# A change to a kernel

A Trainium2 kernel in Tile. Each change is traced through the code before it is run; then its result is given, and at the end why.

## The inputs

From the reference program:

~~~python
D_MODEL = 1024
BATCH = 1
SEQ = 1024
DEPTH = 1
DEC_BATCH = 1
DEC_SEQ = 32
PAST_LEN = 1024
CHUNK = 64
N_HEADS = 8
HEAD_DIM = 64
D_ATTN = N_HEADS * HEAD_DIM
D_CONV = D_MODEL // 2
CONV_WIDTH = 31
D_FF = ((8 * D_MODEL // 3 + 255) // 256) * 256
Q_BLOCK = 128
RMS_EPS = 1e-6
LN_EPS = 1e-5
NEG = -1e30
D_IN = 2 * D_CONV + 3 * D_ATTN + N_HEADS + 2 * D_MODEL
kernel_name = "hybrid_conformer_fox_stream_step"
_drawn_inputs = setup_inputs
def setup_inputs(seed: int = 0) -> dict:
    key = jax.random.key(seed)
    ks = jax.random.split(key, 24)
    L = DEPTH
    def nrm(k, shape, scale):
        return jax.random.normal(k, shape, jnp.float32) * scale
    return {
        "x_prompt": nrm(ks[0], (BATCH, SEQ, D_MODEL), 1.0),
        "x_sample": nrm(ks[1], (DEC_BATCH, DEC_SEQ, D_MODEL), 1.0),
        "cache_k": nrm(ks[2], (L, DEC_BATCH, PAST_LEN, N_HEADS, HEAD_DIM), 1.0),
        "cache_v": nrm(ks[3], (L, DEC_BATCH, PAST_LEN, N_HEADS, HEAD_DIM), 1.0),
        "cache_logf": jax.nn.log_sigmoid(nrm(ks[4], (L, DEC_BATCH, PAST_LEN, N_HEADS), 1.0) + 3.0),
        "state_conv": nrm(ks[5], (L, DEC_BATCH, CONV_WIDTH - 1, D_CONV), 1.0),
        "norm_mix_g": 1.0 + nrm(ks[6], (L, D_MODEL), 0.02),
        "w_in": nrm(ks[7], (L, D_MODEL, D_IN), D_MODEL ** -0.5),
        "b_f": jax.random.uniform(ks[8], (L, N_HEADS), jnp.float32, 1.0, 5.0),
        "w_dw": nrm(ks[9], (L, CONV_WIDTH, D_CONV), CONV_WIDTH ** -0.5),
        "b_dw": nrm(ks[10], (L, D_CONV), 0.02),
        "ln_g": 1.0 + nrm(ks[11], (L, D_CONV), 0.02),
        "ln_b": nrm(ks[12], (L, D_CONV), 0.02),
        "w_conv_pw": nrm(ks[13], (L, D_CONV, D_MODEL), D_CONV ** -0.5),
        "w_attn_o": nrm(ks[14], (L, D_ATTN, D_MODEL), D_ATTN ** -0.5),
        "w_out": nrm(ks[15], (L, D_MODEL, D_MODEL), D_MODEL ** -0.5),
        "norm_ffn_g": 1.0 + nrm(ks[16], (L, D_MODEL), 0.02),
        "w_gate": nrm(ks[17], (L, D_MODEL, D_FF), D_MODEL ** -0.5),
        "w_up": nrm(ks[18], (L, D_MODEL, D_FF), D_MODEL ** -0.5),
        "w_down": nrm(ks[19], (L, D_FF, D_MODEL), D_FF ** -0.5),
        "final_norm_g": 1.0 + nrm(ks[20], (D_MODEL,), 0.02),
    }
def setup_inputs(seed=0):
    import zlib
    import numpy as np
    out = dict(_drawn_inputs(seed))
    spreads = {}
    factors = {'cache_logf': 3.483,
     'b_dw': 4.112,
     'ln_g': 6.708,
     'ln_b': 8.0,
     'norm_ffn_g': 4.089,
     'final_norm_g': 2.942}
    for name, (base, spread) in spreads.items():
        noise = np.random.default_rng([zlib.crc32(name.encode()), seed]).standard_normal(out[name].shape)
        drawn = base * np.exp(spread * noise) if base else spread * noise
        out[name] = __import__('jax').numpy.asarray(drawn.astype(out[name].dtype))
    for name, factor in factors.items():
        out[name] = (out[name] * factor).astype(out[name].dtype)
    return out
~~~

## The kernel

This version passes the check below. Parts that the changes do not touch are left out, as marked.

~~~python
from collections import deque
from contextlib import ExitStack
import concourse.bass as bass
import concourse.tile as tile
from concourse import mybir
from concourse.masks import make_identity
F32 = mybir.dt.float32
FR = mybir.dt.float32r
AF = mybir.ActivationFunctionType
ALU = mybir.AluOpType
PSUM = bass.MemoryType.PSUM
DRAM = bass.MemoryType.DRAM
# ... lines 13 to 17 left out
CH = T // NCH
TT = (128, 128, 96)
KD = 8
H = 8
DC = 512
NFF = 22
W_Q, W_K, W_V, W_F, W_GC, W_GA = 1024, 1536, 2048, 2560, 2568, 3592
# ... lines 25 to 43 left out
A_SUMS = {1: ((0, 0), (1, 1), ALU.add), 2: ((1, 0), (1, 1), ALU.add), 3: ((0, 0),), 4: ((1, 1),),
          5: ((0, 0), (0, 1), ALU.add), 6: ((1, 0), (0, 0), ALU.subtract), 7: ((0, 1), (1, 1), ALU.subtract)}
B_SUMS = {1: ((0, 0), (1, 1), ALU.add), 2: ((0, 0),), 3: ((0, 1), (1, 1), ALU.subtract),
          4: ((1, 0), (0, 0), ALU.subtract), 5: ((1, 1),), 6: ((0, 0), (0, 1), ALU.add), 7: ((1, 0), (1, 1), ALU.add)}
# ... lines 48 to 53 left out
def f32(ap):
    return ap.bitcast(F32)
# ... lines 56 to 77 left out
        self.gen, self.at, self.alive = gen, 0.0, True
# ... lines 79 to 88 left out
class Stream:
# ... lines 90 to 92 left out
    def step(self):
        try:
            if self.ahead:
                with self.tc.high_priority(self.ahead):
# ... lines 97 to 101 left out
    def tick(self):
        self.credit += self.rate
        while self.alive and self.credit >= 1.0:
            self.credit -= 1.0
            self.step()
class Builder:
    def __init__(self, ctx, tc, I, O):
        self.tc, self.nc, self.I, self.O = tc, tc.nc, I, O
        pool = lambda **kw: ctx.enter_context(tc.tile_pool(**kw))
# ... lines 111 to 116 left out
        pool = lambda **kw: self.phase.enter_context(tc.tile_pool(**kw))
        self.up = pool(name="units", bufs=N_U)
# ... lines 119 to 137 left out
    def raw_tile(self, k):
        return self.rawp.tile([P, KD, P], F32, tag="raw", name=self.name("raw"))[:, 0:k, :]
    def w_tile(self, s, k):
        return self.wtp.tile([P, KD, P], FR, tag="w", name=self.name(s))[:, 0:k, :]
# ... lines 142 to 164 left out
    def run_threads(self):
        while any(t.run(self.plan.pe) for t in self.threads):
            self.threads = [t for t in self.threads if t.alive]
    def drain_threads(self):
        while self.threads:
# ... lines 170 to 173 left out
    def task(self, fn, delay=2):
        self.tasks.append((self.clock + delay, fn))
    def drain_tasks(self):
        while self.tasks:
            self.tasks.popleft()[1]()
    def drain_one(self, s):
        while s.alive:
            s.step()
    def drain(self, s):
        while s.alive:
            self.tick()
    def split(self, src, hi, lo, lo_engine=None, hi_engine=None):
        nc = self.nc
        if hi_engine is None:
            nc.scalar.copy(hi, src)
        else:
            hi_engine.tensor_copy(hi, src)
        (lo_engine or nc.gpsimd).tensor_tensor(lo, src, f32(hi), ALU.subtract)
# ... lines 192 to 218 left out
        self.col, at = {}, 0
# ... lines 220 to 225 left out
    def row_load(self, nm, engine):
        n = self.col[nm][1]
        self.rows[nm] = self.C(s="row")[:, 0:P]
        engine.dma_start(self.rows[nm][0:n], self.I[nm].rearrange("o (k p) -> (o k) p", p=P))
    def late_loads(self):
        nc, I = self.nc, self.I
# ... lines 232 to 243 left out
    def constants(self):
        nc, I = self.nc, self.I
# ... lines 246 to 260 left out
        for _ in range(WARM):
            self.transpose(t[:, 0:P], self.ident, P)
    def vectors(self, names):
        nc = self.nc
        t = self.pst()
        for nm in names:
            o, n = self.col[nm]
            self.transpose(t[:, o:o + n], self.rows.pop(nm)[0:n], n)
        o, e = self.col[names[0]][0], sum(self.col[names[-1]])
        nc.vector.tensor_copy(self.vec[:, o:e], t[:, o:e])
    def late_constants(self):
# ... lines 272 to 274 left out
        at = self.col["ln_b"][0]
# ... lines 276 to 289 left out
        nc.scalar.copy(wf[:, :, 0:H], self.wfr)
        nc.vector.tensor_tensor(wf[:, :, H:2 * H], self.wfr, f32(wf[:, :, 0:H]), ALU.subtract)
# ... lines 292 to 295 left out
    def jobs(self):
        I = self.I
        w_in = I["w_in"][0].rearrange("(k p) n -> p k n", p=P)
        L = []
        win = lambda o: L.append((w_in[:, :, o:o + P], KD))
# ... lines 301 to 304 left out
        gates = [(s, j) for s in range(2) for j in range(8)]
        self.early, self.late = gates[:16 - LATE], gates[16 - LATE:]
        gate = lambda s, j: win((W_GC, W_GA)[s] + P * j)
        for s, j in self.early:
            gate(s, j)
# ... lines 310 to 313 left out
        for s, j in self.late:
            gate(s, j)
        w = I["w_conv_pw"][0].rearrange("(k p) n -> p k n", p=P)
        for j in range(8):
            L.append((w[:, :, P * j:P * j + P], 4))
        w = self.wo = I["w_attn_o"][0].rearrange("(k p) n -> p k n", p=P)
        for j in range(2):
            L.append((w[:, :, P * j:P * j + P], 4))
        self.L = L
        self.raw, self.w = {}, {}
        self.at = 0
    def w_load(self, i, unit=False):
        if i < len(self.L) and i not in self.raw:
            src, k = self.L[i]
            r = self.U([k, P], s="raw") if unit else self.raw_tile(k)
            self.nc.sync.dma_start(r, src)
            self.raw[i] = r
    def w_split(self, i, unit=False, lo_engine=None, hi_engine=None):
# ... lines 332 to 335 left out
        if unit:
            hi, lo = self.U([k, P], FR, "whi"), self.U([k, P], FR, "wlo")
        else:
            hi, lo = self.w_tile("whi", k), self.w_tile("wlo", k)
        with self.tc.high_priority(300):
            self.split(self.raw[i], hi, lo, lo_engine or self.w_engine, hi_engine)
        self.plan.on_act(self.plan.pe, 1.0)
        self.w[i] = (hi, lo)
    def products(self, ps, w, rhs, c, ks, n=CH, cols=None):
        nc = self.nc
        hi, lo = w
        m, total = 0, 3 * len(ks)
        for k in ks:
            xh, xl = rhs(k, c)
            for a, b in ((hi, xh), (hi, xl), (lo, xh)):
                lhs = a[:, k, :] if cols is None else a[:, cols, :]
                nc.tensor.matmul(ps[:, :n], lhs, b, start=(m == 0), stop=(m == total - 1))
                m += 1
                if m % 4 == 0:
                    self.tick()
    def dense(self, rhs, evac, unit_next=False):
# ... lines 357 to 362 left out
        for c in range(NCH):
            ps = self.psd()
            self.products(ps, self.w[i], rhs, c, range(self.L[i][1]))
            evac(c, ps[:, :CH])
        del self.w[i], self.raw[i]
    def dense_group(self, n, rhs, evacs, before=lambda c: None):
# ... lines 369 to 375 left out
        for c in range(NCH):
            before(c)
            for i in range(i0, i0 + n):
                ps = self.psd()
                self.products(ps, self.w[i], rhs, c, ks)
                evacs[i - i0](c, ps[:, :CH])
        for i in range(i0, i0 + n):
            del self.w[i], self.raw[i]
    def load_x(self, c, after=lambda r: None):
        nc, I = self.nc, self.I
        tiles = []
        for r, n in enumerate(TT):
# ... lines 388 to 393 left out
            tiles.append(x)
            after(r)
        return tiles
    def x_stats(self, c, xs):
# ... lines 398 to 400 left out
        for r, n in enumerate(TT):
# ... lines 402 to 412 left out
        for r, n in enumerate(TT):
# ... lines 414 to 416 left out
        for r, n in enumerate(TT):
# ... lines 418 to 427 left out
    def x_transposed(self, c, k, xs, t=None):
        t = t or self.x_bank(k)
        for r, n in enumerate(TT):
            self.transpose(t[:, P * r:P * r + n], xs[r][:n, P * k:P * k + P], n)
        return t[:, :CH]
    def x_feature(self, c, k, xs):
# ... lines 434 to 436 left out
        raw = self.C(s="xT")
        nc.scalar.copy(raw, t)
        nc.sync.dma_start(self.xT[k, :, CH * c:CH * c + CH], raw)
        yield
        yield from self.normed(c, k, raw, nc.vector if k % 2 == 0 else nc.gpsimd)
    def normed(self, c, k, x, lo_engine):
        xf = self.C(s="xf")
        self.nc.vector.scalar_tensor_tensor(xf, x, self.g("norm_mix_g", k), self.rbc[c], op0=ALU.mult, op1=ALU.mult)
        hi, lo = self.C(FR, "xh"), self.C(FR, "xl")
        self.nc.scalar.copy(hi, xf)
        yield
        lo_engine.tensor_tensor(lo, xf, f32(hi), ALU.subtract)
        self.xn[k, c] = (hi, lo)
    def x_scaled(self, c, k, xs, t):
# ... lines 451 to 454 left out
        hi, lo = self.C(FR, "xh"), self.C(FR, "xl")
        g = self.g("norm_mix_g", k)
        nc.scalar.activation(hi, t, AF.Copy, scale=g)
        raw = self.C(s="xT")
        nc.scalar.copy(raw, t)
        nc.vector.scalar_tensor_tensor(lo, raw, g, f32(hi), op0=ALU.mult, op1=ALU.subtract)
        self.xn[k, c] = (hi, lo)
        nc.sync.dma_start(self.xT[k, :, CH * c:CH * c + CH], raw)
    def first_products(self, xs):
# ... lines 464 to 467 left out
        def products(i, k):
            hi, lo = self.w[i]
            xh, xl = self.xn[k, 0]
            for m, (a, b) in enumerate(((hi, xh), (lo, xh), (hi, xl))):
                nc.tensor.matmul(ps[i][:, :CH], a[:, k, :], b, start=(k + m == 0), stop=(k == 7 and m == 2))
        def step(c, n=1):
            for _ in range(n):
                next(stats[c], None)
        step(0)
        for i in range(2):
            self.w[i] = self.U([KD, P], FR, "whi"), self.U([KD, P], FR, "wlo")
        def split_half(i, s, *engines):
            self.split(*(x[:, 4 * s:4 * s + 4, :] for x in (self.raw[i],) + self.w[i]), *engines)
# ... lines 481 to 483 left out
        for r, n in enumerate(TT):
# ... lines 485 to 494 left out
        for k in range(KD):
# ... lines 496 to 501 left out
            products(0, k)
            if k + 5 < KD:
                next(features[k + 5])
            if k >= LAG:
                products(1, k - LAG)
# ... lines 507 to 512 left out
        for k in range(KD - LAG, KD):
            products(1, k)
# ... lines 515 to 523 left out
    def first_chunks(self, xs):
        for c in range(NCH):
            st = None
            if c + 1 < NCH:
                st = Stream(self.prep(c + 1, xs[c + 1]), PREP_RATES[c], credit=(-5, 0)[c])
                self.streams.append(st)
            if c == 1:
                for k in range(KD):
                    del self.xn[k, 0]
                re = Stream(self.rescale(0), RESCALE_RATE, credit=-10)
                self.streams.append(re)
            if c == 1:
                ps = [self.psd(), self.psd()]
                for k in range(KD):
                    while (k, c) not in self.xn:
                        pst.step()
                    xh, xl = self.xn[k, c]
                    for i in range(2):
                        hi, lo = self.w[i]
                        for m, (a, b) in enumerate(((hi, xh), (hi, xl), (lo, xh))):
# ... lines 544 to 548 left out
            for i in range((2, 2, 0)[c], 4):
                ps = self.psd()
                self.products(ps, self.w[i], self.rx, c, range(KD))
# ... lines 552 to 578 left out
    def prep(self, c, xs):
        for _ in self.stats[c]:
# ... lines 581 to 589 left out
    def glu(self, t, c, ps, is_gate, scale=None):
# ... lines 591 to 606 left out
        cu, sg = self.cu[t], self.sg.pop((t, c))
# ... lines 608 to 612 left out
        if n < CH:
# ... lines 614 to 616 left out
            nc.scalar.copy(self.cut[:, t, :], cu[:, NP:NP + HIST])
            self.cu_done[t] = True
    def new_history(self):
        nc = self.nc
        for src, dst in ((lambda t: self.cut[:, t, :], self.O["conv_prompt"]),
                         (lambda t: self.cus[:, t, NS:], self.O["conv_sample"])):
            ps = self.pst()
            for t in range(4):
                self.transpose(ps[0:HIST, P * t:P * t + P], src(t), P)
            o = self.U([DC], s="hist")
            nc.scalar.copy(o[0:HIST], ps[0:HIST, 0:DC])
# ... lines 628 to 640 left out
    def conv(self):
        nc = self.nc
        for t in range(4):
            while not self.cu_done.get(t):
# ... lines 645 to 660 left out
    def norm_conv(self):
# ... lines 662 to 709 left out
        del a, b
        yield plan.pe + 2.0
        for t in range(4):
# ... lines 713 to 725 left out
            nc.vector.scalar_tensor_tensor(lo, acc[t], 0.5, f32(hi), op0=ALU.mult, op1=ALU.subtract)
            plan.on_dve(plan.on_act(plan.pe, 1.1), 1.3)
            for i, x in enumerate((hi, lo)):
# ... lines 729 to 731 left out
    def forget_products(self):
        nc, I = self.nc, self.I
# ... lines 734 to 736 left out
        for c in range(NCH):
# ... lines 738 to 745 left out
            nc.scalar.copy(fs[0:16, CH * c:CH * c + CH], ps[0:16, :CH])
    def forget(self):
# ... lines 748 to 754 left out
        ws = self.U([9, 16 + 4 * H], s="ws")
        ft = ws[:, :, 0:16]
# ... lines 757 to 759 left out
        x, a, b, e = (ws[:, :, 16 + H * i:16 + H * i + H] for i in range(4))
# ... lines 761 to 780 left out
        for _ in range(3):
# ... lines 782 to 786 left out
        tot, pre = (self.C()[:, 0:136].rearrange("p (t h) -> p t h", h=H) for _ in range(2))
# ... lines 788 to 810 left out
    def evac_v(self, p, c, ps):
# ... lines 812 to 814 left out
        nc.scalar.copy(self.vf[p][:, CH * c:CH * c + CH], ps)
        if c < NCH - 1:
            return
        vf = self.vf.pop(p)
        vt = self.U([8, P], s="vt")
        v = self.v[p] = [self.U([8, P], FR, "v") for _ in range(2)]
        def part(s):
# ... lines 822 to 825 left out
            nc.scalar.copy(vt[:, ts, :], t.rearrange("p (a b) -> p a b", b=P))
            for hh in range(2):
                src = vt[:, ts, 64 * hh:64 * hh + 64]
                nc.vector.tensor_copy(v[hh][:, ts, 0:64], src)
                nc.gpsimd.tensor_tensor(v[hh][:, ts, 64:128], src, f32(v[hh][:, ts, 0:64]), ALU.subtract)
            if s:
                nc.sync.dma_start(self.vout[:, :, P * p:P * p + P], vt)
        def sample():
            t = self.pst()
            self.transpose(t[0:NS, 0:P], vf[:, NP:T], P)
            nc.scalar.copy(self.vs[0:NS, P * p:P * p + P], t[0:NS, 0:P])
# ... lines 837 to 839 left out
    def evac_k(self, p, c, ps):
        nc = self.nc
        if c == 0:
            self.kf[p] = self.U([T], s="kf")
            self.k[p] = [self.U([NP], FR, "k") for _ in range(2)]
# ... lines 845 to 847 left out
        nc.scalar.copy(kf[:, CH * c:CH * c + CH], ps)
        for hh in range(2):
# ... lines 850 to 852 left out
            nc.gpsimd.tensor_tensor(k[b, cs], kf[a, cs], f32(k[a, cs]), ALU.subtract)
        if c < NCH - 1:
            return
        kf = self.kf.pop(p)
        nc.vector.tensor_copy(self.ksf[:, p, :], kf[:, NP:T])
        kt = self.U([8, P], s="kt")
        def part(s):
# ... lines 860 to 862 left out
            nc.scalar.copy(kt[:, 4 * s:4 * s + 4, :], t.rearrange("p (a b) -> p a b", b=P))
            if s:
                nc.sync.dma_start(self.kout[:, :, P * p:P * p + P], kt)
        def sample():
# ... lines 867 to 869 left out
            nc.scalar.copy(o[0:NS, 0:P], t[0:NS, 0:P])
# ... lines 871 to 875 left out
    def evac_q(self, p, c, ps):
        nc = self.nc
        n = min(CH, NP - CH * c)
        hi, lo = self.C(FR, "qh"), self.C(FR, "ql")
        nc.scalar.activation(hi, ps, AF.Copy, scale=-0.125)
        nc.vector.scalar_tensor_tensor(lo, ps, -0.125, f32(hi), op0=ALU.mult, op1=ALU.subtract)
        for i, x in enumerate((hi, lo)):
# ... lines 883 to 887 left out
    def q_load(self, p, hh, half):
        q = self.U([2, 512], FR, "q")
        src = self.qd[p, :, 64 * hh:64 * hh + 64, 512 * half:512 * half + 512].rearrange("a p n -> p a n")
        for d in range(2):
            self.nc.sync.dma_start(f32(q[64 * d:64 * d + 64]), src)
        return q
    def attention(self):
# ... lines 895 to 906 left out
        def bias(n):
# ... lines 908 to 910 left out
            nc.vector.tensor_scalar(cr[:, 0:nk], ck[:, 0:nk], ck[:, nk - 256:nk - 255], None, op0=ALU.subtract)
# ... lines 912 to 915 left out
        def scores(n, b):
# ... lines 917 to 924 left out
            for j, o in enumerate(range(0, nk, cut)):
# ... lines 926 to 928 left out
            mx, z = self.S([P, 1]), self.S([P, 1])
# ... lines 930 to 934 left out
            nc.vector.tensor_tensor_reduce(lk, s, ck, 1.0, 3e38, ALU.add, ALU.min, mx)
            if b:
                mask(cr, nk - 2 * P)
            nc.scalar.activation(l[:, 0:nk], l[:, 0:nk], AF.Exp, bias=mx, scale=-1.0, accum_out=z)
            nc.vector.reciprocal(z, z)
            nc.vector.tensor_scalar(l[:, 0:nk], l[:, 0:nk], z, None, op0=ALU.mult)
        def transposed(n, j):
# ... lines 942 to 954 left out
            for a, e in parts:
                nc.scalar.copy(pt[:, 0, a:e], t[:, a:e])
            for a, e in parts:
                nc.vector.tensor_tensor(pt[:, 1, a:e], t[:, a:e], f32(pt[:, 0, a:e]), ALU.subtract)
# ... lines 959 to 966 left out
        def finish(n, o):
# ... lines 968 to 971 left out
            nc.scalar.copy(tmp[0:64, 0:256], o[64:128, 0:256])
            nc.vector.tensor_tensor(osb[p][64 * hh:64 * hh + 64, 256 * g:256 * g + 256], o[0:64, 0:256],
                                    tmp[0:64, 0:256], ALU.add)
            if (hh, g) == (1, 3):
                nc.sync.dma_start(self.od[p, :, 0:NP], osb.pop(p))
                self.k.pop(p)
                self.v.pop(p)
# ... lines 979 to 981 left out
        def score_thread():
            for n in range(N):
                p, hh, g = items[n]
                while not (self.c_done and self.ready.get(p)) or n > done["t"] + LOOK:
# ... lines 986 to 1003 left out
        def transpose_thread():
            for n in range(N):
                g = items[n][2]
                for b in (1, 0):
                    while (n, b) not in probs:
                        yield None
                yield plan.ready(max(probs[n, 0], probs[n, 1]))
                for j in range(g + 1):
                    while len(pts) > 2:
# ... lines 1013 to 1019 left out
                lt.pop((n, 0)), lt.pop((n, 1)), crel.pop(n)
                done["t"] += 1
        def value_thread():
            for n in range(N):
# ... lines 1024 to 1026 left out
                for j in range(g + 1):
                    while (n, j) not in pt_ready:
                        yield None
                    yield plan.ready(pt_ready[n, j])
                    values(n, j, pts.pop((n, j)), o)
# ... lines 1032 to 1034 left out
        def sample_thread():
            for u in range(2):
                while done["t"] < (30, 28)[u] or not self.ready.get(2 * u + 1):
# ... lines 1038 to 1041 left out
    def sample_attention(self, u):
        nc, I = self.nc, self.I
# ... lines 1044 to 1047 left out
        for i in range(2):
            kr.append(self.U([8, P], s="kr"))
# ... lines 1050 to 1056 left out
        nc.vector.tensor_scalar(l, l, cq, None, op0=ALU.subtract)
# ... lines 1058 to 1065 left out
        for i in range(2):
            kT.append(self.U([NP], s="kT"))
            for s in range(2):
# ... lines 1069 to 1072 left out
                nc.scalar.copy(kT[i][:, 512 * s:512 * s + 512], t)
                plan.t_used(plan.on_act(plan.on_pe(0.44), 0.5))
            vr.append(self.U([8, P], s="vr"))
# ... lines 1076 to 1097 left out
        for a in range(2):
# ... lines 1099 to 1102 left out
            nc.scalar.copy(pT[:, 4 * a:4 * a + 4, :], t.rearrange("p (a b) -> p a b", b=P))
# ... lines 1104 to 1108 left out
        nc.scalar.copy(pT2[0:NS], t[0:NS, 0:P])
# ... lines 1110 to 1128 left out
    def gates(self, blocks):
        nc = self.nc
        for s, j in blocks:
            def evac(c, ps):
                x = self.C(s="gate")
                if (s, j) in self.late:
                    nc.scalar.copy(x, ps)
                else:
                    nc.scalar.activation(x, ps, AF.Sigmoid)
                nc.sync.dma_start(self.gd[s, j, :, CH * c:CH * c + CH], x)
                if (s, j) == self.late[-3] and c < 2:
                    g = self.U([T], s="g")
                    nc.sync.dma_start(g, self.gd[0, c])
                    self.loaded[c] = [g[:, CH * i:CH * i + CH] for i in range(NCH)]
                if (s, j) == self.late[-1]:
                    self.conv_operand(c)
            self.dense(self.rx, evac)
    def gate_load(self, s, j, c):
        x = self.C(s="gate")
        self.nc.sync.dma_start(x, self.gd[s, j, :, CH * c:CH * c + CH])
        return x
    def conv_operand(self, c):
        nc = self.nc
        for k in range(KD):
            del self.xn[k, c]
        for t in range(4):
            self.cc[t, c] = self.C(FR, "cch"), self.C(FR, "ccl")
            for i, x in enumerate(self.cc[t, c]):
                nc.sync.dma_start(f32(x), self.ccd[t, i, :, CH * c:CH * c + CH])
    def mixers(self, region):
# ... lines 1159 to 1161 left out
        def gated(j):
# ... lines 1163 to 1165 left out
            x = loaded.pop(j)
            def evac(c, ps):
                nc.vector.tensor_mul(x[c], ps, x[c])
                (nc.sync if j < 5 else nc.gpsimd).dma_start(self.md[j, :, CH * c:CH * c + CH], x[c])
            return evac
        self.dense_group(2, rc, (gated(0), gated(1)))
        for j in range(2, 8):
            self.dense(rc, gated(j))
        self.cc.clear()
        self.drain_threads()
        region.close()
    def pools(self):
        self.phase.close()
        self.phase = ExitStack()
        return lambda **kw: self.phase.enter_context(self.tc.tile_pool(reuse_waits="tile", **kw))
    def tokens_in_pairs(self):
        pool = self.pools()
        self.pa, self.pb = pool(name="first", bufs=N_A), pool(name="second", bufs=N_B)
        self.tp = pool(name="passing", bufs=N_D)
        self.wx = pool(name="weights2", bufs=N_WX)
        self.rawx = pool(name="raws2", bufs=2)
        self.sums = pool(name="sums", bufs=2)
        self.pd = pool(name="psd2", bufs=7, space=PSUM)
        self.pt = pool(name="pst2", bufs=1, space=PSUM)
        I = self.I
        rows = lambda w: w.rearrange("(k p) n -> p k n", p=P)
        cols = lambda w, j: w[:, :, P * j:P * j + P]
        n = len(self.L)
        self.start_queue([cols(self.wo, j) for j in range(8)] + [cols(rows(I["w_out"][0]), j) for _ in range(2) for j in range(8)], 4)
        for i in range(2):
            self.raws[i] = self.raw.pop(n - 2 + i)
        self.begun = 2
        wg, wu = rows(I["w_gate"][0]), rows(I["w_up"][0])
        self.units = [(cols(wg, f), cols(wu, f)) for f in range(NFF)]
    def Q(self, pool, dt=F32, s="q"):
        return pool.tile([P, 4, CW], dt, tag="q", name=self.name(s))
    def D(self, s="d"):
        return self.tp.tile([P, 2, CW], F32, tag="d", name=self.name(s))
    def start_queue(self, queue, slots):
        self.queue, self.slots, self.raws, self.taken, self.begun = queue, slots, {}, 0, 0
    def fetch(self, ahead):
        while self.begun < min(self.taken + ahead, len(self.queue)):
            i, src = self.begun, self.queue[self.begun]
            k = src.shape[1]
            r = self.raw_in_turn(i % self.slots if i >= 4 else 0, k)
            self.nc.sync.dma_start(r, src)
            self.raws[i] = r
            self.begun += 1
    def raw_in_turn(self, i, k):
        if i < 2:
            return self.raw_tile(k)
        return self.rawx.tile([P, KD, P], F32, tag="raw", name=self.name("rawx"))[:, 0:k, :]
    def take(self):
        self.fetch(1)
        r = self.raws.pop(self.taken)
        self.taken += 1
        return r
    def block(self, later=False):
        r = self.take()
# ... lines 1225 to 1239 stand in the diff
        for k in range(hi.shape[1]):
            xh, xl = rhs(k)
# ... lines 1242 to 1280 stand in the diff
            self.split(x, *oh[c], nc.vector)
        def gate(j, g, p=None):
            if (1, j) in late:
                g = g if p is None else g[:, 2 * p:2 * p + 2, :]
                nc.scalar.activation(g, g, AF.Sigmoid)
        def products(j, w, g, c):
            ps = self.psd()
            self.block_products(ps, w, lambda k: (oh[c][0][:, k, :], oh[c][1][:, k, :]), CW)
            nc.vector.tensor_mul(g[:, c, :], ps[:, :CW], g[:, c, :])
        def sums(j, g, m, p):
            if j % 2 == 0:
                mx[p, j // 2] = self.Q(self.pb, FR, "mh"), self.Q(self.pb, FR, "ml")
            cs = slice(2 * p, 2 * p + 2)
            x = g[:, cs, :]
            nc.vector.tensor_add(x, x, m[:, cs, :])
            b = 2 * (j % 2)
            hi, lo = (t[:, b:b + 2, :] for t in mx[p, j // 2])
            nc.scalar.copy(hi, x)
            lows.append(lambda: nc.vector.tensor_tensor(lo, x, f32(hi), ALU.subtract))
# ... lines 1300 to 1309 stand in the diff
                    gate(j, gm[j][0], c // 2)
            for j in range(3):
                if j == 2 and c == 0:
                    ws.append(self.block())
                products(j, ws[j], gm[j][0], c)
                if c % 2:
                    sums(j, *gm[j], c // 2)
            low()
# ... lines 1318 to 1346 stand in the diff
        self.z = [{}, {}]
        def xt_load(p, j):
            xts.append(self.D("xt"))
            o = 2 * CW * p
            nc.sync.dma_start(xts[-1].rearrange("p c n -> p (c n)"), self.xT[j, :, o:o + 2 * CW])
        def sum_squares():
            if len(accs) == 2:
# ... lines 1354 to 1370 stand in the diff
                hi, lo = out.pop(i)
                for a, x in enumerate((hi, lo)):
                    nc.sync.dma_start(self.w1d[ORDER.index(i), :, 4 * a:4 * a + 4, :], f32(x))
# ... lines 1374 to 1383 stand in the diff
                    h[j // 4, c] = self.Q((self.pa, self.pb)[p], s="h")
                ps = self.psd()
                self.block_products(ps, wj, lambda k: (x[:, 2 * (k % 2) + c, :] for x in self.mx[p, k // 2]), CW)
                x = h[j // 4, c][:, j % 4, :]
                nc.vector.tensor_add(x, ps[:, :CW], xt[:, c, :])
                o = CW * (2 * p + c)
                nc.sync.dma_start(self.hd[j, :, o:o + CW], x)
                nc.scalar.activation(sq[:, c, :], x, AF.Square)
                if c == 0:
                    if low:
                        low(nc.vector)
                    sum_squares()
                    if n in FIRST:
                        preps[0](FIRST[n])
                    if n == 8:
                        work = self.pair_operand(0, h0, accs.pop(), EARLY)
                        h0 = None
                elif n in FIRST:
                    store(FIRST[n])
                for _ in range((c if n == 8 else 1 + c) if work else 0):
                    next(work, None)
            accs.append(sq)
            if j == 7:
                for k in range(4):
                    del self.mx[p, k]
                if p == 0:
                    h0, h = h, {}
            if n == 14:
                self.turn = 0
                self.third = self.unit_load(2)
        sum_squares()
        for _ in work:
            pass
        self.unit, self.work = preps[0](""), self.pair_operand(1, h, accs.pop(), ORDER)
    def pair_operand(self, p, h, acc, order):
        nc = self.nc
        a, r = self.D("na"), self.D("nr")
        for c, t in enumerate((self.pst(), self.psd())):
            nc.tensor.matmul(t[:, :CW], self.ones, acc[:, c, :], start=True, stop=True)
            nc.scalar.activation(r[:, c, :], t[:, :CW], AF.Ln, bias=self.eps_rms, scale=1.0 / 1024)
            nc.scalar.activation(a[:, c, :], t[:, :CW], AF.Identity, bias=self.eps_rms, scale=1.0 / 1024)
        acc = None
        nc.scalar.activation(r, r, AF.Exp, scale=-0.5)
        nc.vector.scalar_tensor_tensor(a, a, -0.5, r, op0=ALU.mult, op1=ALU.mult)
        nc.vector.tensor_mul(a, a, r)
        nc.vector.scalar_tensor_tensor(r, a, 1.5, r, op0=ALU.add, op1=ALU.mult)
        a = None
        yield
        left = {q: sum(q in B_SUMS[i] for i in order) for q in h}
        normed = set()
        low = None
        pool = (self.pa, self.pb)[p]
        for i in order:
            terms = B_SUMS[i]
            for q in terms[:2]:
                if q not in normed:
# ... lines 1440 to 1448 left out
            if len(terms) > 1:
                x = self.Q(self.pb, s="sum")
                nc.vector.tensor_tensor(x, h[terms[0]], h[terms[1]], terms[2])
            for q in terms[:2]:
                left[q] -= 1
                if left[q] == 0:
                    del h[q]
            yield
            if low:
                self.low_part(p, pool, *low)
            hi = self.Q(pool, FR, "zh")
            nc.scalar.copy(hi, x)
            low = i, x, hi
            x = None
            yield
        self.low_part(p, pool, *low)
    def low_part(self, p, pool, i, x, hi):
        lo = self.Q(pool, FR, "zl")
        self.nc.vector.tensor_tensor(lo, x, f32(hi), ALU.subtract)
# ... lines 1468 to 1470 left out
    def unit_weights(self, r, lo_engine, pools):
        nc = self.nc
        out, sums = {}, {}
        def prep(steps):
            for step in steps.split():
                at = int(step[1])
                i = ORDER[at]
                terms = A_SUMS[i]
                a = [r[b][:, 4 * h:4 * h + 4, :] for b, h in terms[:2]]
                if step[0] == "s":
                    if len(terms) > 1:
                        sums[i] = pools(F32, "ws")[:, 0:4, :] if callable(pools) else self.sums.tile([P, 4, P], F32, tag="s", name=self.name("ws"))
                        nc.vector.tensor_tensor(sums[i], a[0], a[1], terms[2])
                else:
                    t = pools(FR, "whl") if callable(pools) else self.wx_tile(pools[at])
                    out[i] = t[:, 0:4, :], t[:, 4:8, :]
                    self.split(sums.pop(i, a[0]), *out[i], lo_engine)
                a = None
                if step == "p6":
                    r.clear()
            return out
        return prep
    def seven_products(self, w, p, between):
# ... lines 1494 to 1500 left out
        for i in ORDER:
# ... lines 1502 to 1507 left out
            for k in range(4):
                for m, (x, z) in enumerate(((hi, zh), (hi, zl), (lo, zh))):
# ... lines 1510 to 1512 left out
            if i in copies:
                nc.scalar.copy(copies[i], banks[b])
            if i == 2:
                nc.gpsimd.tensor_tensor(t2, t2, t5, ALU.add)
                nc.gpsimd.tensor_tensor(t1, t1, t2, ALU.subtract)
            if i == 6:
                add(t1, banks["d"], t1)
            if i == 7:
                add(t2, banks["a"], t2, ALU.subtract)
# ... lines 1522 to 1530 left out
    def unit_load(self, f):
        out = []
        for i, src in enumerate(self.units[f]):
            r = self.raw_in_turn(2 * self.turn + i, KD)
            self.nc.sync.dma_start(r, src)
            out.append(r)
        self.turn = 1 - self.turn
        return out
    def second_unit(self):
        out = {}
        for at, i in enumerate(ORDER):
            t = self.wx_tile(self.wtp if at < 3 else self.wx)
# ... lines 1543 to 1545 left out
    def ffn_up(self):
        nc = self.nc
        order = list(range(NFF)) + [0]
# ... lines 1549 to 1551 left out
        for n, f in enumerate(order):
# ... lines 1553 to 1555 left out
            elif raws:
                prep = self.unit_weights(raws.popleft(), nc.gpsimd, [self.wtp] * 3 + [self.wx] * 4)
            steps = STEPS_1 if n == 1 else STEPS
            step = 0
            for p in (0, 1) if 0 < n < NFF else (n > 0,):
                def between():
# ... lines 1562 to 1565 left out
                    if n < 2 and p == 0 and n + step > 2:
                        for _ in range(1 + (n + step > 3)):
                            next(work, None)
                if n == p == 1:
                    for _ in work:
# ... lines 1571 to 1576 left out
            if n + 3 < len(order):
                raws.append(self.unit_load(order[n + 3]))
            cur = prep = None
        self.z = w = None
    def ffn_down(self, region):
        nc = self.nc
        pool = self.pools()
        first = pool(name="hidden", bufs=3 * FF_PARTS[0])
# ... lines 1585 to 1597 left out
        self.fetch(2)
        w = self.block()
        def hidden(f0, part):
# ... lines 1601 to 1603 left out
            out = [(new(pool, FR, "hh"), new(pool, FR, "hl")) for _ in range(nf)]
            xs = [new(self.up if part else first, F32, "hid") for _ in range(nf)]
            chunks = [slice(CH * c, CH * c + CH) for c in range(NCH)]
            for cs in chunks if f0 == 1 else (slice(0, T),):
                for f, x in enumerate(xs):
                    nc.sync.dma_start(x[:, cs], self.hidd[(f0 + f) % NFF, :, cs])
            for cs in chunks:
                for x, (hi, lo) in zip(xs, out):
# ... lines 1612 to 1614 left out
        for part, nf in enumerate(FF_PARTS):
            rh = self.runit(hid)
            if part == len(FF_PARTS) - 1:
                region.close()
# ... lines 1619 to 1621 left out
            for j in range(KD):
                if part == 0:
                    h = self.U([T], s="h")
                    nc.sync.dma_start(h, self.hd[j])
                    self.h.append(h)
                h, wj = self.h[j], w
                self.fetch(2)
                if j < KD - 1 or part + 2 < len(FF_PARTS):
                    w = self.block()
                if j == 4:
                    nxt = hidden(f0, part + 1)
                for c in range(NCH):
                    ps = self.psd()
                    self.block_products(ps, wj, lambda k: rh(k, c), CH)
                    s = h[:, CH * c:CH * c + CH]
                    nc.vector.tensor_add(s, ps[:, :CH], s)
            hid = nxt
    def last_part(self, nf, rh):
        nc, I = self.nc, self.I
        ws = []
        for f in range(nf):
            r = self.take()
            hi, lo = self.U([KD, P], FR, "whi"), self.U([KD, P], FR, "wlo")
            self.split(r, hi, lo)
            ws.append((hi, lo))
# ... lines 1647 to 1650 left out
        for c in range(NCH - 1):
            for j in range(KD):
                ps = self.psd()
                m = 0
                for f in range(nf):
                    xh, xl = rh(f, c)
                    hi, lo = ws[f]
# ... lines 1658 to 1664 left out
            if c == 0:
                self.streams.append(Stream(self.residual_rows(ht), ROW_RATE))
            self.streams.append(Stream(self.output(c), OUT_RATE))
        c = NCH - 1
        while len(ht) < len(TT):
            self.tick()
        for r, n in enumerate(TT):
# ... lines 1672 to 1675 left out
            for s, (a, e) in enumerate(parts):
# ... lines 1677 to 1679 left out
                for f in range(nf):
                    xh, xl = (x[:, P * r:P * r + n] for x in rh(f, c))
                    hi, lo = (x.rearrange("p k n -> p (k n)")[:, cols] for x in ws[f])
# ... lines 1683 to 1691 left out
        while self.streams:
# ... lines 1693 to 1707 left out
    def residual_rows(self, ht):
        for r, n in enumerate(TT):
# ... lines 1710 to 1712 left out
            for s in range(2):
                self.nc.scalar.copy(h[:n, 512 * s:512 * s + 512], ps[s][:n])
            ht.append(h)
            yield
    def output(self, c):
        nc = self.nc
        yield
        for r, n in enumerate(TT):
# ... lines 1721 to 1757 left out
    def build(self):
# ... lines 1759 to 1761 left out
        self.mx, self.z, self.cc = {}, {}, {}
        self.c_done, self.rbc, self.loaded = False, {}, {}
        self.M = {"p": mybir.EngineType.PE, "a": mybir.EngineType.Activation, "d": mybir.EngineType.DVE}
# ... lines 1765 to 1771 left out
        self.gd = D([2, KD, P, T], "gd")
        self.md, self.hd = D([KD, P, T], "md"), D([KD, P, T], "hd")
        self.hidd = D([NFF, P, T], "hidd")
        self.w1d = D([7, P, KD, P], "w1d")
        tok = lambda nm: self.O[nm][0, 0].rearrange("t h d -> t (h d)")
        self.kout = tok("k_prompt").rearrange("(t p) c -> p t c", p=P)
        self.vout = tok("v_prompt").rearrange("(t p) c -> p t c", p=P)
        self.ksout = tok("k_sample")
        self.jobs()
        self.constant_loads()
        with self.tc.manual_schedule(engines={mybir.EngineType.SP}):
            r0 = self.raw[0] = self.raw_tile(KD)
            half = lambda s: nc.sync.dma_start(r0[:, 4 * s:4 * s + 4, :], self.L[0][0][:, 4 * s:4 * s + 4, :])
            xs = {0: self.load_x(0, lambda r: r == 0 and half(0))}
            half(1)
            self.w_load(1)
            xs[1] = self.load_x(1)
            self.w_load(2, True)
            self.w_load(3, True)
            xs[2] = self.load_x(2)
        self.constants()
        self.vs = self.K1([P, DC], "vs")
        self.qbd = self.K1([P, 4, 64], "qbd")
        nc.gpsimd.memset(self.qbd, 0.0)
        self.ksf, self.os = self.K1([P, 4, NS], "ksf"), self.K([P, 4, NS], "os")
        with self.tc.manual_schedule(engines=set(self.M.values())):
            self.first_products(xs)
            self.late_loads()
            self.first_chunks(xs)
        for i in range(4):
            del self.w[i], self.raw[i]
        self.at = 4
        xs.clear()
        cv = Stream(self.conv(), CONV_RATE)
        self.w_engine = nc.vector
        self.streams.append(cv)
        for t in range(2, 4):
            self.dense(self.rx, lambda c, ps: self.glu(t, c, ps, True))
            self.dense(self.rx, lambda c, ps: self.glu(t, c, ps, False))
        self.task(self.new_history, 30)
        region = ExitStack()
        M = self.M
        self.gates(self.early)
        self.forget_products()
        self.streams.append(Stream(self.forget(), FORGET_RATE))
        for p in range(4):
            self.dense(self.rx, lambda c, ps: self.evac_v(p, c, ps))
            self.dense(self.rx, lambda c, ps: self.evac_q(p, c, ps))
            self.dense(self.rx, lambda c, ps: self.evac_k(p, c, ps))
            if p == 0:
                self.drain(cv)
                self.w_engine = nc.gpsimd
                self.drain_tasks()
                region.close()
                region.enter_context(self.tc.manual_schedule(engines={M["p"]}))
                self.attention()
        self.task(lambda: nc.sync.dma_start(tok("v_sample"), self.vs[0:NS]))
        while self.norm.alive:
            self.tick()
# ... lines 1831 to 1839 stand in the diff
        self.ffn_down(region)
        self.phase.close()
_INS = ["x_prompt", "x_sample", "cache_k", "cache_v", "cache_logf", "state_conv", "norm_mix_g", "w_in", "b_f", "w_dw",
        "b_dw", "ln_g", "ln_b", "w_conv_pw", "w_attn_o", "w_out", "norm_ffn_g", "w_gate", "w_up", "w_down",
        "final_norm_g"]
_OUTS = [("y_prompt", (1, 1024, 1024)), ("y_sample", (1, 32, 1024)), ("k_prompt", (1, 1, 1024, 8, 64)),
         ("v_prompt", (1, 1, 1024, 8, 64)), ("logf_prompt", (1, 1, 1024, 8)), ("conv_prompt", (1, 1, 30, 512)),
         ("k_sample", (1, 1, 32, 8, 64)), ("v_sample", (1, 1, 32, 8, 64)), ("logf_sample", (1, 1, 32, 8)),
         ("conv_sample", (1, 1, 30, 512))]
def kernel(**inputs):
    import numpy as _np
    import concourse.bacc as _bacc
    from concourse.bass_utils import run_bass_kernel_spmd as _run
    nc = _bacc.Bacc("TRN2", target_bir_lowering=False, num_devices=1)
    arrays, I, O = {}, {}, {}
    for name in _INS:
        a = _np.ascontiguousarray(inputs[name])
        arrays[f"in_{name}"] = a
        I[name] = nc.dram_tensor(f"in_{name}", a.shape, F32, kind="ExternalInput").ap()
    for name, shape in _OUTS:
        O[name] = nc.dram_tensor(f"out_{name}", shape, F32, kind="ExternalOutput").ap()
    with tile.TileContext(nc) as tc, ExitStack() as ctx:
        Builder(ctx, tc, I, O).build()
    r = _run(nc, [arrays], core_ids=[0])
    return tuple(r.results[0][f"out_{name}"] for name, _ in _OUTS)
~~~

## The check

Each version is built for the chip and then run in the instruction-level simulator with its race detector on. The run must end, and the outputs must be finite and agree with the reference within bounds. A version can fail by a data race, a semaphore race, a deadlock, NaN or inf, wrong values, a read of memory that it has not written, or a refusal by the build. The simulator fills memory that was never written with NaN and refuses most reads of bytes that still belong to an earlier tile. Tile gives a tile its slot at its first write; tiles of one tag take their slots in the order in which the code first writes them, while other ready work may be reordered; a deadlock over slots is found when the kernel is built. The race detector takes semaphore waits and drains, with what follows from them, as order. Queue order serves between TensorE's matmuls and transposes, except in the row-tile case below; on another engine it does not order a compute instruction's write after an earlier compute instruction's read, whatever the distance. It also counts as data races, when nothing orders them, two engines on one PSUM bank and 32-partition quadrant, reads included; two matmuls from different row tiles of one tiling mode into one bank and quadrant; and two Pool instructions in which different Q7 cores both read or both write the same 16 partitions, the cores being counted from each operand's start partition. A wait on an engine's compute instruction covers its earlier compute instructions. Most reads of SBUF or PSUM bytes last written under another tensor's name are refused, padding included.

## Change 1, to the kernel above

~~~diff
--- before.py
+++ after.py
@@ -1225,15 +1225,18 @@
         k = r.shape[1]
         if k <= 4:
             t = self.w_tile("whl", KD)
-            hi, lo = t[:, 0:k, :], t[:, 4:4 + k, :]
+            w = [t[:, 0:k, :], t[:, 4:4 + k, :]]
         else:
-            hi, lo = self.w_tile("whi", k), self.w_tile("wlo", k)
-        self.nc.scalar.copy(hi, r)
-        low = lambda engine: engine.tensor_tensor(lo, r, f32(hi), ALU.subtract)
+            w = [self.w_tile("whi", k)]
+        self.nc.scalar.copy(w[0], r)
+        def low(engine):
+            if len(w) == 1:
+                w.append(self.w_tile("wlo", k))
+            engine.tensor_tensor(w[1], r, f32(w[0]), ALU.subtract)
         if later:
-            return (hi, lo), low
+            return w, low
         low(self.nc.gpsimd)
-        return hi, lo
+        return w
     def block_products(self, ps, w, rhs, n):
         hi, lo = w
         m, total = 0, 3 * hi.shape[1]
@@ -1242,39 +1245,29 @@
             for a, b in ((hi, xh), (hi, xl), (lo, xh)):
                 self.nc.tensor.matmul(ps[:, :n], a[:, k, :], b, start=(m == 0), stop=(m == total - 1))
                 m += 1
-    def attn_out(self):
+    def attn_out(self, region, begin):
         nc = self.nc
         late = set(self.late)
-        o = []
+        o = {}
         def load_o(c):
-            o.append(self.Q(self.pa, s="o"))
+            o[c] = self.Q(self.pa, s="o")
             e = min(CW, NP - CW * c)
             nc.sync.dma_start(o[c][:, :, 0:e], self.od[:, :, CW * c:CW * c + e].rearrange("a p n -> p a n"))
         def gates(j):
-            return [self.Q(self.pb if j < 3 else self.pa, s="gate") for _ in range(2)]
+            return [self.Q(self.pb if j in (2, 3, 4) else self.pa, s="gate") for _ in range(2)]
         def load(x, src, p=None):
             cs = slice(0, 4) if p is None else slice(2 * p, 2 * p + 2)
             ts = slice(CW * cs.start, CW * cs.stop)
             nc.sync.dma_start(x[:, cs, :].rearrange("p c n -> p (c n)"), src[:, ts])
-        gm = [gates(j) for j in range(3)]
-        load_o(0)
-        load_o(1)
-        for p in range(2):
-            for j in range(3):
-                load(gm[j][0], self.gd[1, j], p)
-            if p == 0:
-                load_o(2)
-                load_o(3)
-            for j in range(3):
-                load(gm[j][1], self.md[j], p)
+        gm = {j: gates(j) for j in range(3)}
+        oh, mx, lows = {}, {}, []
         def loads(j):
-            out = gates(j)
-            for x, src in zip(out, (self.gd[1, j], self.md[j])):
-                load(x, src)
-            return out
-        oh, mx, lows = {}, {}, []
+            if j < 8:
+                gm[j] = gates(j)
+                for x, src in zip(gm[j], (self.gd[1, j], self.md[j])):
+                    load(x, src)
         def split_o(c):
-            x = o.pop(0)
+            x = o.pop(c)
             if c == 3:
                 nc.vector.tensor_copy(x[:, :, NP - CW * c:CW], self.os)
             oh[c] = self.Q(self.pa, FR, "oh"), self.Q(self.pa, FR, "ol")
@@ -1300,10 +1293,24 @@
         def low():
             while lows:
                 lows.pop(0)()
-        split_o(0)
-        ws = [self.block() for _ in range(2)]
+        load_o(0)
+        load_o(1)
+        with self.tc.high_priority(300):
+            split_o(0)
+            ws = [self.block() for _ in range(2)]
+            split_o(1)
+        for j in range(3):
+            load(gm[j][0], self.gd[1, j], 0)
         self.fetch(2)
-        split_o(1)
+        load_o(2)
+        load_o(3)
+        for j in range(3):
+            load(gm[j][1], self.md[j], 0)
+        for a, src in enumerate((self.gd[1], self.md)):
+            for j in range(3):
+                load(gm[j][a], src[j], 1)
+        region.close()
+        region.enter_context(self.tc.manual_schedule(engines=self.all_engines))
         for c in range(4):
             if c % 2 == 0:
                 for j in range(3):
@@ -1318,29 +1325,44 @@
             if c < 2:
                 split_o(c + 2)
             if c == 2:
-                nxt = loads(3)
+                loads(3)
+                loads(4)
                 self.fetch(3)
-                w = self.block()
-        ws, gm = None, None
+                ws.append(self.block())
+            if c == 3:
+                gate(3, gm[3][0])
+                for j in range(3):
+                    ws[j] = None
+                    del gm[j]
+        ws.append(self.block())
         for j in range(3, 8):
-            (g, m), wj = nxt, w
-            gate(j, g)
+            g, m = gm.pop(j)
             self.fetch(3)
-            nxt = loads(j + 1) if j < 7 else None
-            w, wlow = self.block(True) if j == 7 else (self.block(), None)
+            loads(j + 2)
             for c in range(4):
-                products(j, wj, g, c)
-                if c == 0 and wlow:
+                products(j, ws[j], g, c)
+                if j == 7 and c == 0:
                     wlow(nc.vector)
                 if c % 2 == 0:
                     low()
                 else:
                     sums(j, g, m, c // 2)
+                if c == 1 and j < 7:
+                    gate(j + 1, gm[j + 1][0])
+                if c == 1 and j == 7:
+                    begin()
+                if c == 2:
+                    if j < 6:
+                        ws.append(self.block())
+                    else:
+                        w, wlow = self.block(True)
+                        ws.append(w)
+            ws[j] = None
             g = m = None
         low()
         self.mx = mx
-        return w
-    def out_proj(self, w):
+        return ws[8:], wlow
+    def out_proj(self, region):
         nc = self.nc
         xts, accs = [], []
         work = None
@@ -1354,17 +1376,24 @@
                 x = accs.pop()
                 nc.vector.tensor_add(accs[0], accs[0], x)
         order = [(p, j) for p in range(2) for j in range(8)]
-        xt_load(0, 0)
-        nc.scalar.preload_act_table_set("natural_log_exp_and_others")
+        def xt_loads(n):
+            while len(xt_at) < min(n, len(order)):
+                xt_load(*order[len(xt_at)])
+                xt_at.append(n)
         def tile(dt, s):
             return self.Q(self.pa, dt, s).rearrange("p c n -> p (c n)")[:, 0:NP].rearrange("p (k n) -> p k n", n=P)
-        preps = []
-        for f in range(2):
-            r = [tile(F32, "raw") for _ in range(2)]
-            for x, src in zip(r, self.units[f]):
-                nc.sync.dma_start(x, src)
-            preps.append(self.unit_weights(r, nc.vector, tile if f else [self.wx] * 7))
-            r = x = None
+        preps, xt_at = [], []
+        def begin():
+            self.fetch(3)
+            xt_loads(2)
+            nc.scalar.preload_act_table_set("natural_log_exp_and_others")
+            for f in range(2):
+                r = [tile(F32, "raw") for _ in range(2)]
+                for x, src in zip(r, self.units[f]):
+                    nc.sync.dma_start(x, src)
+                preps.append(self.unit_weights(r, nc.vector, tile if f else [self.wx] * 7))
+                r = x = None
+        ws, low = self.attn_out(region, begin)
         def store(steps):
             out = preps[1](steps)
             for i in list(out):
@@ -1374,10 +1403,12 @@
         h = {}
         for n, (p, j) in enumerate(order):
             self.fetch(3)
-            if n + 1 < len(order):
-                xt_load(*order[n + 1])
-            wj, xt = w, xts.pop(0)
-            w, low = self.block(True) if n + 1 < len(order) else (None, None)
+            xt_loads(n + (3 if n < 6 else 2))
+            wj, xt = ws.pop(0), xts.pop(0)
+            if n:
+                w, low = self.block(True) if n + 1 < len(order) else (None, None)
+                ws.append(w)
+                w = None
             sq = self.D("sq")
             for c in range(2):
                 if j % 4 == 0:
@@ -1831,9 +1862,10 @@
         self.gates(self.late)
         self.mixers(region)
         E = mybir.EngineType
-        region.enter_context(self.tc.manual_schedule(engines={E.PE, E.SP, E.Activation, E.DVE, E.Pool}))
+        self.all_engines = {E.PE, E.SP, E.Activation, E.DVE, E.Pool}
+        region.enter_context(self.tc.manual_schedule(engines={E.PE, E.SP}))
         self.tokens_in_pairs()
-        self.out_proj(self.attn_out())
+        self.out_proj(region)
         self.ffn_up()
         region.close()
         region.enter_context(self.tc.manual_schedule(engines={E.SP}))
~~~

### Trace

1. Hunks in order.
- `block`: the weight pair becomes a list `w`; for k > 4 the `wlo` tile (tag "w") is made inside `low`.
- `attn_out` head: `o` and `gm` become dicts; gate tiles for j = 2, 3, 4 come from `self.pb`, the rest from `self.pa`; `loads` stores into `gm`.
- Start: `split_o(0)`, two blocks and `split_o(1)` run at high priority, then the loads, then the region is swapped.
- Main loops: weights and gates are prepared two ahead; `begin()` is called at j = 7, c = 1.
- `out_proj`: `begin` holds the old prologue; `xt_loads` runs up to three ahead (tag "d"); `ws` is a queue.
- `build`: manual schedule is PE and SP first, all engines later.

2. Which weight does each `products` use? Before the loop `ws` holds blocks 0 and 1; j = 2, c = 0 appends 2; c = 2 appends 3; after the loop 4. j = 3, 4, 5 at c = 2 append 5, 6, 7. j = 6 appends 8 (first `w_out` block, `later`), and j = 7 appends 9. So `ws[j]` is block j for every j in 0..7, present before its use.

3. Is a list with only `hi` ever unpacked by `hi, lo = w`? Block 8 gets its low part by `wlow(nc.vector)` at j = 7, c = 0, while `wlow` is still block 8's; c = 2 rebinds it to block 9's. The return is `ws[8:], wlow`. In `out_proj`, n = 0 pops block 8 and skips `block`, and at c == 0 `low(nc.vector)` completes block 9. n = 1 pops 9 and takes 10; n = 14 pops 22 and takes 23; n = 15 pops 23 and appends None. The queue has 8 + 16 = 24 entries, so every pair is complete at its unpacking.

4. Raw slots, `i % 4` after the first four. At the top of j = 7 `taken` is 9, so `fetch(3)` reaches 9, 10, 11 (indices 1, 2, 3) while raw 8 (index 0) is held for its low part. `begin`'s own `fetch(3)` adds nothing. At n = 0 `taken` is 10 and raw 12 reuses index 0; raw 8's low part, its last reader, was traced at j = 7, c = 0. At n = 2 raw 13 takes index 1 after raw 9's low part is traced at n = 0. At n >= 1 `taken` is 9 + n, which is also what the old order gave. From j = 7 on, none of these raw loads waits on something traced later.

5. Tag "w" slots; the buffer count is not printed. The old code held three `ws` plus `w`, four tiles, and in `out_proj` two full pairs, four tiles. New: blocks 0 to 3 at c = 2 is four; after `ws[j] = None`, 3 and 4; j = 3: 3, 4, 5. At j = 7, c = 2: block 7, 8 hi, 8 lo, 9 hi, four. n = 0: 8 and 9 complete, four. n = 1: block 8's last matmuls are traced at n = 0, before this `block`, so block 8's pair is gone first. The peak does not grow, and making `wlo` late is what keeps it so.

6. `self.pa` slots. After the early loads: `oh` 0 and 1 (4), gates 0 and 1 (4), `o` 2 and 3 (2) = 10. In `split_o(3)` at c = 1: 8 + 4 + 1 = 13. At j = 5 `loads(7)`: `oh` 8 plus pairs 5, 6, 7 = 14. At j = 7 in `begin`, after the products of c = 0 and 1: `oh` 2 and 3 (4) + pair 7 (2) + four raw tiles = 10; the leftover lambda of j = 6 was popped by `low()` at c = 0. Is N_A at least 14? Its line is left out. `pair_operand` puts a "zh" and a "zl" for each of the seven products into `self.pa`, and `self.z` keeps them until after `ffn_up`: that points to 14.
If it were smaller, would it cycle? The blocked instruction would be an SP load. For j = 5, weight loads up to block 9 are already issued and pair 5's readers need no later SP transfer. For `begin`, raws 9 to 11 and all gates are already loaded, and the `oh` readers follow without SP. So a shortage gives a delay, not a cycle.

7. `self.pb`. Gates 2, 3, 4 take six; `mx` for j = 0..2 takes 4 × 2 = 8, so 14 at c = 3. At j = 4, gate pair 3 is freed and 4 more `mx` come: 12 + 2 = 14. Then `mx` reaches 16 with no gates left; the old code also kept all 16. The old start was 6 + 8 = 14. Within that.

8. Tag "d" in `out_proj`. For n < 6, at `xt_loads`: old `xt` plus three ahead = 4, `accs` 2, total 6; after the pop, 3 + 2 + new `sq` = 6. Old code at n = 8, c = 1: two `xt`, `sq`, `acc`, `na`, `nr` = 6. From n = 6 the look-ahead falls to the old two before `pair_operand` starts. Equal peak; no new wait.

9. Are gates activated once, before use and under a sigmoid table? `gate(3, ...)` at c = 3; j = 3..6 at c = 1 do gates 4..7. `gm[j + 1]` exists since `loads(j + 2)` runs one trip earlier. The last sigmoid is at j = 6, before the `preload_act_table_set` in `begin` at j = 7; afterwards ACT only copies until Square and the Ln/Exp work. The Trainium skill's ScalarE page says that cheap functions such as copy are in every set. Nothing is lost there.

10. Deferred lows: `lows` lambdas hold `x`, `hi`, `lo`; at c = 3 `low()` precedes `del gm[j]`, and after j = 7 a final `low()` completes `mx` before `self.mx = mx`. Each `mx` low half is written before `block_products` reads it.

11. New order at the start. `split_o(0)` and `(1)` read tiles filled by `load_o(0)` and `load_o(1)`, traced before. `o.pop(c)` with c = 2, 3 finds `load_o(2)`, `load_o(3)`. The first-half gate and `md` loads for j < 3 precede the loop; the second halves follow in the `a` loop, covering all six tiles. ACT, DVE and Pool are free there; Tile places the waits, and the oh writes come in code order. No PE instruction lies in that stretch. `self.all_engines` is set before `out_proj`.

12. Operands: `split_o` keeps scalar copy plus vector subtract on SBUF; `low` on gpsimd reads SBUF only. PSUM pools are untouched: `psd2` 7 banks, `pst2` 1. Names: `wlow` is bound at j = 6; `preps` and `xt_at` are bound before `begin` runs; `w` is unused at n = 0.

13. Weighing: arithmetic is unchanged, every read has an earlier write, slot peaks match the old ones except `self.pa` at 14, whose limit is unprinted. The riskiest new access is the four raw loads in `begin`; the remaining products need no later SP load. The forecast is a pass, with a slot deadlock as the remaining risk.

Verdict before the run: it passes the check (chance of passing: 82 in 100).

### Result

The version passed the check.

## Why change 1 passed

A near version deadlocked:

~~~text
DeadlockException: Deadlock detected!
Tile ol1334_7643 (needed by I-7645, InstTensorTensor from kernel.py::191) is waiting for a slot of tag 'q' of pool 'first' (bufs=14); all of that tag's slots are held by gate1302_7489, gate1303_7490, gate1304_7491, gate1305_7492, gate1306_7493, gate1307_7494, o1319_7522, oh1310_7499, oh1314_7509, oh1324_7582, oh1333_7642, ol1311_7500, ol1315_7510, ol1325_7583.
If the tiles on a line above must be live at the same time, raise bufs= for their tag or give some of them another tag.
  line 1893, in kernel: with tile.TileContext(nc) as tc, ExitStack() as ctx:
~~~

From that version to this one:

~~~diff
--- before.py
+++ after.py
@@ -1255,5 +1255,5 @@
             nc.sync.dma_start(o[c][:, :, 0:e], self.od[:, :, CW * c:CW * c + e].rearrange("a p n -> p a n"))
         def gates(j):
-            return [self.Q(self.pb if j in (3, 4) else self.pa, s="gate") for _ in range(2)]
+            return [self.Q(self.pb if j in (2, 3, 4) else self.pa, s="gate") for _ in range(2)]
         def load(x, src, p=None):
             cs = slice(0, 4) if p is None else slice(2 * p, 2 * p + 2)
~~~

The place that the near version could not pass is `split_o(3)`, called at c = 1, in tag 'q' of pool 'first'. The message gives that pool 14 slots, and the diff between the two versions leaves its size alone.

The deciding line is `gates`. With `j in (2, 3, 4)` sent to `self.pb`, pool 'first' holds two gate pairs (4), one `o` tile and, once `split_o(3)` ends, eight `oh`/`ol` tiles: 13 of 14. The near version sent only `(3, 4)` there, so three pairs (6) stood beside `o1319_7522`, four `oh` and three `ol`, which makes 14. `ol1334_7643`, needed by I-7645, was the fifteenth.

That shortage is a cycle. `o1319_7522` is likely the input of the blocked subtraction itself. The gate tiles go free only after their products and sums at c = 3, and the `oh`/`ol` tiles serve later products; the products at c = 3 need the missing `ol`. The rule comes from the message and the code: tiles of one tag that must be live together may not outnumber its slots.

Two later places, recounted from the code, also fit: 8 + 6 at `loads(7)`, exactly 14, and 4 + 2 + 4 = 10 in `begin`, which follows the last products of `oh` 0 and 1. A deadlock at build gives no program, so the near version reaches no chip.

The trace in hindsight. The forecast was right. Step 6 decided it: its "8 + 4 + 1 = 13" recounts correctly, as does its peak of 14 at `loads(7)`.

Step 6 is false in "the blocked instruction would be an SP load" and "a shortage gives a delay, not a cycle": at `split_o(3)` the blocked write is I-7645, an InstTensorTensor, and one slot short there is a deadlock. Step 13 leans on that claim when it names `begin` as the riskiest place; the near run failed earlier, at `split_o(3)`.

The size of 'first' rested on a left-out line; the inference of 14 was correct, and the message settles it. The sizes of 'second', 'passing' and tag "w" stay unprinted; the pass shows only that they suffice.

To carry over. When tiles move between pools or loads move earlier, count every live tile of the tag at each write, compute writes included. At a shortage, ask whether any holder can be freed without the blocked instruction.
